# A change to a kernel

A Trainium2 kernel in raw Bass. Each change is traced through the code before it is run; then its result is given, and at the end why.

## The inputs

From the reference program:

~~~python
D_MODEL = 2048
BATCH = 1
SEQ = 256
DEPTH = 1
CHUNK = 64
Q_BLOCK = 128
SB_HEADS = 8
SB_HEAD_DIM = 128
D_SB = SB_HEADS * SB_HEAD_DIM
D_CONV = D_MODEL // 2
CONV_WIDTH = 31
D_FF = 4 * D_MODEL
EPS = 1e-6
IN_SPLITS = (D_SB, D_SB, D_SB, D_CONV, D_CONV, D_MODEL, D_MODEL)
D_IN = sum(IN_SPLITS)
MEM_LEN = 256
RMS_EPS = 1e-6
DN_HEAD_DIM = 128
DN_WIDTH = D_MODEL // 2
DN_HEADS = DN_WIDTH // DN_HEAD_DIM
DN_CONV = 4
DN_CHUNK = 64
RW_HEAD_DIM = 64
RW_WIDTH = D_MODEL - DN_WIDTH
RW_HEADS = RW_WIDTH // RW_HEAD_DIM
RW_DECAY_LORA = 64
RW_AAA_LORA = 64
RW_GATE_LORA = 128
RW_GN_EPS = 64e-5
DN_COLS = 4 * DN_WIDTH + 2 * DN_HEADS
RW_COLS = 3 * RW_WIDTH + RW_DECAY_LORA + RW_AAA_LORA + RW_GATE_LORA
IN_COLS = DN_COLS + RW_COLS
XA_HEADS = 4
XA_HEAD_DIM = 128
XA_WIDTH = XA_HEADS * XA_HEAD_DIM
FFN_HIDDEN = 4 * D_MODEL
_drawn_inputs = setup_inputs
def setup_inputs(seed=0):
    out = dict(first_inputs(seed))
    for name, value in second_inputs(seed + 1).items():
        if name != "x":
            out[name + "_2"] = value
    return out
def setup_inputs(seed=0):
    import zlib
    import numpy as np
    out = dict(_drawn_inputs(seed))
    spreads = {}
    factors = {'g_conv_ln': 3.865,
     'b_conv_ln': 4.654,
     'g_post_mix': 3.362,
     'g_pre_mlp': 3.772,
     'g_post_mlp': 4.06,
     'mix_norm_w_2': 4.854,
     'dn_norm_w_2': 64.0,
     'rw_w2_2': 64.0,
     'rw_a0_2': 5.393,
     'rw_a2_2': 5.964,
     'rw_k_k_2': 64.0,
     'rw_k_a_2': 8.0,
     'rw_ln_w_2': 175.908,
     'rw_ln_b_2': 200.0,
     'xa_norm_w_2': 42.911,
     'mem_norm_w_2': 43.053,
     'ffn_norm_w_2': 35.328,
     'final_norm_w_2': 21.082}
    for name, (base, spread) in spreads.items():
        noise = np.random.default_rng([zlib.crc32(name.encode()), seed]).standard_normal(out[name].shape)
        drawn = base * np.exp(spread * noise) if base else spread * noise
        out[name] = jnp.asarray(drawn.astype(out[name].dtype))
    for name, factor in factors.items():
        out[name] = (out[name] * factor).astype(out[name].dtype)
    return out
~~~

## The kernel

This version passes the check below. Parts that the changes do not touch are left out, as marked.

~~~python
from contextlib import ExitStack
import numpy as np
import concourse.bass as bass
from concourse import mybir
F32 = mybir.dt.float32
F32R = mybir.dt.float32r
ALU = mybir.AluOpType
ACT = mybir.ActivationFunctionType
AX = mybir.AxisListType
P = 128
T = 256
D = 2048
# ... lines 13 to 28 left out
    at, out = 0, {}
# ... lines 30 to 47 left out
    before = (i[:, None] < i[None, :]).astype(np.float32)
# ... lines 49 to 65 left out
        self.k0, self.x_from, self.bias, self.tiles, self.norm = k0, x_from, bias, tiles, norm
# ... lines 67 to 91 left out
    def at(self, name, r=0):
        return r * len(self.names) + self.names.index(name) + 1
    def done(self, ins, name, r=0):
# ... lines 95 to 103 left out
def build_program(nc, a, out):
    plan = Plan()
    ctx = ExitStack()
    with ctx:
        base = 16640
        top = [base]
        def at(name, shape, dt, offset=None):
            size = 4 * int(np.prod(shape[1:]))
            if offset is None:
                offset = top[0]
                top[0] += (size + 31) // 32 * 32
            return nc.alloc_sbuf_tensor_at(name, shape, dt, offset=offset)
        def sem(name):
            return ctx.enter_context(nc.semaphore(name))
# ... lines 118 to 144 left out
        p4 = ctx.enter_context(nc.psum_tensor("p4", [P, 4, 512], F32))
        ps = [p4[:, n] for n in range(4)]
# ... lines 147 to 203 left out
        def run_blocks(eng, n, unroll, body, after=None, each=None):
            whole = n // unroll
            if after is None and each is None and whole > 1:
                with eng.Fori(0, whole) as i:
                    for v in range(unroll):
                        body(i, v)
            else:
                for t in range(whole * unroll):
# ... lines 212 to 214 left out
            for v in range(n - whole * unroll):
                body(whole, v)
                if after:
                    after(whole * unroll + v)
        def wide(slab):
            return slab.rearrange("p (a b) n -> p a (b n)", b=2)
        def load_weights(sp, g, part=0):
# ... lines 222 to 234 left out
            def block(i, v):
                first = sp.snap(g.n0 + (i * g.unroll + v) * g.bw) if not isinstance(i, int) else g.n0 + (i * g.unroll + v) * g.bw
                for j in range(g.groups):
# ... lines 238 to 240 left out
                    sp.dma_start(wide(raw[:, slot]) if g.tokens else raw[:, slot],
                                 w[:, k:k + g.kg, bass.ds(first, g.bw)]).then_inc(raw_in[slot], 16)
# ... lines 243 to 248 left out
        def split_lo_one(dve, g, j):
            slot, turn, s = g.slab(0, 0, j)
            dve.wait_ge(hi_ready, s + 1)
            nc.vector.tensor_tensor(lo[:, slot], raw[:, slot], hi[:, slot].bitcast(F32), ALU.subtract).then_inc(lo_ready, 1)
# ... lines 253 to 260 left out
        def take_half(act, g, i, v):
# ... lines 262 to 269 left out
            else:
                for t in range(2):
                    c = g.bias + 2 * (i * g.unroll + v) + t
                    ins = nc.scalar.activation(half[:, t], pg[:, par, t, T:2 * T], ACT.Identity,
                                               bias=vec[:, bass.ds(c, 1)])
                ins.then_inc(half_out, 1)
        def gemm_act(act, g, after=None, follows=None, each=None, left=0, after_first=False):
# ... lines 277 to 288 left out
        def split_lo(dve, g, i, v, each=None, left=0):
            for j in range(g.groups - left):
# ... lines 291 to 293 left out
                nc.vector.tensor_tensor(lo[:, slot, :, wide_], raw[:, slot, :, wide_], hi[:, slot, :, wide_].bitcast(F32),
                                        ALU.subtract).then_inc(lo_ready, 1)
                if each:
                    each()
        def evacuate(dve, g, i, v):
# ... lines 299 to 301 left out
            if g.tokens:
                dve.wait_ge(slab_used, g.slab(i, v, g.groups - 1)[2] + 1 + RING)
                place = into[:, :, bass.ds(2 * t, 2), off:off + BW]
# ... lines 305 to 307 left out
                elif g.last and isinstance(t, int) and t == g.blocks - 1:
                    for tt, out_of in enumerate((acc_first, evacuated)):
                        nc.vector.tensor_tensor(place[:, tt], place[:, tt], sums[:, tt], ALU.add).then_inc(out_of, 1)
# ... lines 311 to 314 left out
            place = into[:, bass.ds(tile + 2 * t, g.tiles), off:off + T]
# ... lines 316 to 362 left out
            rest = into[:, bass.ds(tile + 2 * t, 2), T:2 * T]
            nc.vector.tensor_tensor(rest, sq[:, :, :], place.bitcast(F32), ALU.subtract).then_inc(evacuated, 1)
        def gemm_dve(dve, g, after=None, follows=None, each=None, left=0, ahead=None):
# ... lines 366 to 395 left out
        def gemm_pe(pe, g, after=None, x_tiles=None, of=None, each=None, begun=0):
# ... lines 397 to 458 left out
        def first_dve(dve, j):
            for k in range(4 * j, 4 * j + 4):
                dve.wait_ge(first_hi, k + 1)
                nc.vector.scalar_tensor_tensor(out=xb[:, k, T:2 * T], in0=resid[:, k], scalar=v1("g_pre_mix", k),
                                               in1=xb[:, k, 0:T].bitcast(F32), op0=ALU.mult,
                                               op1=ALU.subtract).then_inc(x_ready, 1)
# ... lines 465 to 475 left out
        def norm_root(act, n):
# ... lines 477 to 480 left out
            act_link(nc.scalar.activation(rs[:, :], ps[0][:, 0:T], ACT.Ln, scale=1.0 / D, bias=EPS))
# ... lines 482 to 506 left out
        def mem_dve(dve, k):
            dve.wait_ge(mem_hi, k + 1)
            nc.vector.scalar_tensor_tensor(out=xb[:, k, T:2 * T], in0=work[:, MEM + k, PAD:COLS], scalar=v2("mem_norm_w_2", k),
                                           in1=xb[:, k, 0:T].bitcast(F32), op0=ALU.mult,
                                           op1=ALU.subtract).then_inc(x_ready, 1)
        def mem_root_act(act):
            rs_mem = work[:, MEM_RS, PAD:COLS]
            act.wait_ge(mem_sum, DT + 1)
            act_link(nc.scalar.activation(rs_mem, ps[1][:, 0:T], ACT.Ln, scale=1.0 / D, bias=EPS))
            nc.scalar.activation(rs_mem, rs_mem, ACT.Exp, scale=-0.5).then_inc(mem_rs, 1)
        def mem_total(pe):
            pe.wait_ge(mem_sum, DT)
            nc.tensor.matmul(ps[1][:, 0:T], lhsT=const("ones"), rhs=work[:, MEM_SUM, PAD:COLS], start=True,
# ... lines 520 to 534 left out
        def norm_total(pe, n):
            pe.wait_ge(norm_used, DT * (n + 1))
            nc.tensor.matmul(ps[0][:, 0:T], lhsT=const("ones"), rhs=sq_sum[:, :], start=True, stop=True).then_inc(norm_sum, 1)
        xm = small[:, 120:136]
        token_tot, token_std, token_inv = small[:, 128:130], small[:, 136:138], small[:, 138:140]
        def warm(n):
            for _ in range(n):
                nc.tensor.matmul(ps[3][:, 0:T], lhsT=const("ones"), rhs=cst[:, 0:2], start=True, stop=True)
# ... lines 543 to 573 left out
        turned_bank = lambda q: p4[:, 2 * (q % 2):2 * (q % 2) + 2, :]
# ... lines 575 to 651 left out
        def gained_dve(dve, m, gain, k):
            dve.wait_ge(norm_hi, DT * m + k + 1)
            nc.vector.scalar_tensor_tensor(out=xa[:, k, T:2 * T], in0=resid[:, k], scalar=gain(k),
                                           in1=xa[:, k, 0:T].bitcast(F32), op0=ALU.mult,
                                           op1=ALU.subtract).then_inc(x_ready, 1)
# ... lines 657 to 663 left out
        def norm_pe(pe, n, k0=0, k1=DT):
            for k in range(k0, k1):
                pe.wait_ge(norm_sq, DT * n + k + 1)
                ins = nc.tensor.matmul(ps[0][:, 0:T], lhsT=const("ones"), rhs=sq[:, k % 2],
# ... lines 668 to 671 left out
        def norm_split_dve(dve, m, x, src, off, tile0, gain, x_tiles, tmp=half, k0=0, k1=DT):
            for k in range(k0, k1 + 1):
# ... lines 674 to 679 left out
                if k > k0:
                    dve.wait_ge(norm_hi, DT * m + k)
                    nc.vector.tensor_tensor(x[:, k - 1, T:2 * T], tmp[:, (k - 1) % 2],
                                            x[:, k - 1, 0:T].bitcast(F32), ALU.subtract).then_inc(x_ready, 1)
# ... lines 684 to 779 left out
        both = lambda name: const(name)[:, None, :].to_broadcast([P, 2, P])
        def att_pe(pe, m):
            h = m // 2
            if m % 2 == 0 and h > 0:
# ... lines 784 to 786 left out
                nc.tensor.matmul(ps[3][:, 0:P], lhsT=vt[:, 0], rhs=la[:, 0:P], start=True, stop=True)
                nc.tensor.matmul(ps[3][:, P:T], lhsT=vt[:, 0], rhs=la[:, P:T], start=True, stop=False)
                nc.tensor.matmul(ps[3][:, P:T], lhsT=vt[:, 1], rhs=la[:, T:3 * P], start=False,
# ... lines 790 to 792 left out
            if m % 2 == 0:
# ... lines 794 to 799 left out
                nc.tensor.matmul(ps[0][:, 0:T], lhsT=k[:, 0:P], rhs=q, start=True, stop=True)
                nc.tensor.matmul(ps[0][:, T:3 * P], lhsT=k[:, P:T], rhs=q[:, P:T], start=True,
                                 stop=True).then_inc(att_z, 1)
                nc.tensor.transpose(ps[2][:, 0:P], v[:, 0:P], const("ident"))
                nc.tensor.transpose(ps[2][:, P:T], v[:, P:T], const("ident")).then_inc(att_vp, 1)
            else:
                pe.wait_ge(att_sp, h + 1)
                nc.tensor.matmul(diag(ps[1][:, 0:3 * P]), lhsT=const("upto"), rhs=diag(la), start=True, stop=True)
                nc.tensor.matmul(ps[1][:, P:T], lhsT=const("upto"), rhs=la[:, P:T], start=True, stop=False)
                nc.tensor.matmul(ps[1][:, P:T], lhsT=const("ones"), rhs=la[:, T:3 * P], start=False,
                                 stop=True).then_inc(att_s, 1)
        def att_act(act, m):
            h = m // 2
            if m % 2 == 0 and h > 0:
                act.wait_ge(att_o, h)
                nc.scalar.activation(xb[:, h - 1, 0:T], ps[3][:, 0:T], ACT.Copy).then_inc(att_hi, 1)
            if h >= SB_H:
                return
            if m % 2 == 0:
# ... lines 819 to 821 left out
                nc.scalar.activation(vt[:, :, :], ps[2][:, 0:T].rearrange("p (a b) -> p a b", a=2),
# ... lines 823 to 830 left out
        def att_dve(dve, m):
            h = m // 2
            if m % 2 == 0 and h > 0:
                dve.wait_ge(att_hi, h)
                nc.vector.tensor_tensor(xb[:, h - 1, T:2 * T], ps[3][:, 0:T], xb[:, h - 1, 0:T].bitcast(F32),
                                        ALU.subtract).then_inc(att_lo, 1)
            if h >= SB_H:
                return
            if m % 2 == 0:
# ... lines 840 to 842 left out
                nc.vector.tensor_scalar(zs[:, :], ps[0][:, 0:3 * P], SB_D ** -0.5, None, ALU.mult).then_inc(att_zs, 1)
# ... lines 844 to 846 left out
                nc.vector.tensor_tensor(diag(la), diag(la), both("before"), ALU.mult).then_inc(att_sp, 1)
            else:
                dve.wait_ge(att_s, h + 1)
                dve_link(nc.vector.tensor_tensor(zs[:, :], zs[:, :], ps[1][:, 0:3 * P], ALU.subtract))
# ... lines 851 to 854 left out
        def ln_sum_pe(pe, c0, c1):
            pe.wait_ge(conv_done, 1)
            pe.wait_ge(att_zs, SB_H)
            for c in range(c0, c1):
                ins = nc.tensor.matmul(ps[0][:, 0:T], lhsT=const("ones"), rhs=work[:, TY + c, PAD:COLS],
# ... lines 860 to 862 left out
        def ln_pe(pe, m):
            if m == 2:
                pe.wait_ge(ln_sq, 1)
                for c in range(8):
                    ins = nc.tensor.matmul(ps[1][:, 0:T], lhsT=const("ones"), rhs=work[:, 16 + c, PAD:COLS],
                                           start=(c == 0), stop=(c == 7))
                ins.then_inc(ln_var, 1)
        def ln_act(act, m):
# ... lines 871 to 873 left out
            if m == 2:
                act.wait_ge(ln_var, 1)
                act_link(nc.scalar.activation(rs[:, :], ps[1][:, 0:T], ACT.Ln, scale=1.0 / CV, bias=EPS))
# ... lines 877 to 886 left out
        def ln_mid_dve(dve):
            dve.wait_ge(ln_sum, 1)
            nc.vector.scalar_tensor_tensor(out=conv_y, in0=ps[0][:, None, 0:T].to_broadcast([P, 8, T]),
                                           scalar=-1.0 / CV, in1=conv_y, op0=ALU.mult, op1=ALU.add).then_inc(ln_mid, 1)
        def ln_dve(dve, m):
# ... lines 892 to 905 left out
            if m == 6:
                dve.wait_ge(ln_hi, 1)
                nc.vector.tensor_tensor(xb[:, 8:16, T:2 * T], conv_y, xb[:, 8:16, 0:T].bitcast(F32),
                                        ALU.subtract).then_inc(x_ready, 16)
# ... lines 910 to 918 left out
        def merge_dve(dve, m):
            if m >= 1:
                dve.wait_ge(merged_hi, m)
                nc.vector.tensor_tensor(pair(xa, m - 1, T, 2 * T), pair(gates(TGS), m - 1),
                                        pair(xa, m - 1).bitcast(F32), ALU.subtract).then_inc(x_ready, 2)
            if m < 8:
                dve.wait_ge(evacuated, g_cvo.b0 + m + 3)
                nc.vector.tensor_tensor(pair(gates(TGS), m), pair(gates(TGS), m), pair(gates(TGC), m),
                                        ALU.add).then_inc(merged, 1)
        def last_slab(g):
            return g.s0 + g.blocks * g.groups - 1
        def blocks_out(eng, g):
            eng.wait_ge(evacuated, g.b0 + g.blocks + 2)
        def v2(name, i=0):
            c = NV1 + V2[name] + i
            return vec[:, c:c + 1]
        w2in = a["w_in_2"]
        DQ, DK, DV, DZ, RR, RK, RV, RL, RG, GA, GB = 0, 8, 16, 24, 32, 40, 48, 56, 57, 58, 59
        g_dn = Gemm(plan, "dn", w2in, D, 0, 1024, xa, "normed", (work, DQ, PAD), norm=4)
        g_gab = Gemm(plan, "gab", w2in, D, 4096, BW, xa, "normed", (work, GA, PAD), tiles=1, norm=4)
        g_vz = Gemm(plan, "dn vz", w2in, D, 1024, 3072, xa, "normed", (work, DK, PAD), norm=4)
        g_rl = Gemm(plan, "rw lora", w2in, D, 4112 + 3072, BW, xa, "normed", (work, RL, PAD), norm=4)
        g_rk = Gemm(plan, "rw k", w2in, D, 4112 + 1024, 1024, xa, "normed", (work, RK, PAD), norm=4)
        g_rr = Gemm(plan, "rw r", w2in, D, 4112, 1024, xa, "normed", (work, RR, PAD), norm=4)
        g_rv = Gemm(plan, "rw v", w2in, D, 4112 + 2048, 1024, xa, "normed", (work, RV, PAD), norm=4)
        g_oa = Gemm(plan, "w_out dn", a["w_out_2"], D // 2, 0, D, xb, "add", (resid, 0, 0))
        g_ob = Gemm(plan, "w_out rw", a["w_out_2"], D // 2, 0, D, xb, "add", (resid, 0, 0), x_from=8, k0=D // 2)
        g_xq = Gemm(plan, "xa_q", a["xa_wq_2"], D, 0, 512, xa, "normed", (work, 8, PAD), norm=5, single=range(2))
        g_xo = Gemm(plan, "xa_o", a["xa_wo_2"], 512, 0, D, xb, "add", (resid, 0, 0), single=range(8))
        ff2 = []
        for p in range(FF_PIECES):
            ff2 += [Gemm(plan, f"w1_{p}", a["ffn_w1_2"], D, p * D, D, xa, "relu2", (xb, 0, 0), norm=6),
                    Gemm(plan, f"w2_{p}", a["ffn_w2_2"], D, 0, D, xb, "tokens add", (acc, 0, PAD), k0=p * D)]
        def over(name, shape, region, byte):
            start = {"xa": xa_at, "xb": xb_at, "work": work_at}[region]
            return at(name, shape, F32, start + byte)
        masks = over("masks", [P, LEVELS, HALF], "work", 60 * COLS * 4)
        dnc = over("dnc", [P, 24, T], "xb", 0)
        slot = lambda name, n: over(name, [P, 8, P], "xb", 4096 * n)
        dn_at_, dn_n, dn_e, dn_v = (slot(f"dn_{x}", n) for n, x in ((0, "attn"), (1, "n"), (6, "e"), (7, "v")))
        dn_xx = over("dn_xx", [P, 2, 2, 4, HALF], "xb", 4096 * 2)
        dn_xt = slot("dn_xt", 3)
        dn_nm, dn_tt = (over(f"dn_{x}", [P, 8, HALF], "xb", 4096 * n) for n, x in ((4, "nm"), (5, "tt")))
        dn_eq = over("dn_eq", [P, 4, P], "xb", 4096 * 2)
        dn_v0 = over("dn_v0", [P, 4, P], "xb", 4096 * 6)
        dn_s1 = over("dn_s1", [P, 4, P], "xb", 4096 * 6 + 2048)
        dn_v1 = over("dn_v1", [P, 4, P], "xb", 4096 * 5)
        dn_k0 = sq[:, :, :].rearrange("p a (b c) -> p (a b) c", b=2)
        dn_sq = over("dn_sq", [P, 8, T], "xb", 0)
        dn_rr = over("dn_rr", [P, 8, T], "xb", 8192)
        dn_s8 = sq_sum
        shift_d = at("shift_d", [P, 2, T], F32)
        gt, gc, eg, nbeg = small[:, 0:32], small[:, 32:48], small[:, 48:64], small[:, 64:80]
        ea, rw_mid, fac, omka = small[:, 80:81], small[:, 81:97], small[:, 97:105], small[:, 105:113]
        al = small[0:2 * DN_H, 113:115]
        rw_c = over("rw_c", [P, 16, P + 1], "work", 8 * COLS * 4)
        rw_ep = over("rw_ep", [P, 16, P + 1], "work", 0)
        rw_em = over("rw_em", [P, 16, P + 1], "work", 16 * COLS * 4)
        rw_d = over("rw_d", [P, 8, T], "work", 24 * COLS * 4)
        rw_bn = rw_d
        rw_kf = over("rw_kf", [P, 8, T], "work", 0)
        rw_vt = over("rw_vt", [P, 8, 2, P], "work", 8 * COLS * 4)
        rw_bt = over("rw_bt", [P, 8, P], "work", 16 * COLS * 4)
        rw_kt = over("rw_kt", [P, 8, P], "work", 16 * COLS * 4 + 4096)
        rw_tt = over("rw_tt", [P, 8, HALF], "work", GA * COLS * 4)
        rw_kk = over("rw_kk", [P, 8, T], "xb", 16384)
        rw_a = over("rw_a", [P, 8, T], "xb", 16384 + 8192)
        rw_lw = [over("rw_lw0", [P, 512], "xb", 18432), over("rw_lw1", [P, 512], "xb", 22528)]
        rw_nm = [over(f"rw_nm{c}", [P, 8, HALF], "xa", 2048 * c) for c in range(2)]
        rw_rh = over("rw_rh", [P, 4, RW_D], "xa", 4096)
        rw_sa = [over(f"rw_sa{c}", [P, 4, RW_D], "xa", 5120 + 1024 * c) for c in range(2)]
        rw_st = over("rw_st", [P, 2, RW_D], "xa", 7168)
        rw_xx = over("rw_xx", [P, 2, 2, 4, HALF], "xa", 8192)
        rw_xt = over("rw_xt", [P, 8, P], "xa", 12288)
        rw_mat = {n: over("rw_" + n, [P, 8, P], "xa", 16384 + 4096 * i) for i, n in enumerate(("ba", "ka", "br", "kr"))}
        rw_g2 = over("rw_g2", [P, 1024], "xa", 20480)
        xs = over("xs", [P, 8, T], "work", 16 * COLS * 4)
        xp = over("xp", [P, 8, T], "work", 16 * COLS * 4 + 8192)
        xv = over("xv", [P, 4, 2, P], "work", 16 * COLS * 4 + 16384)
        inv_pe = [x + s_ for l in range(LEVELS) for x in ([f"t{l}", f"u{l}"] if l else ["t0"]) for s_ in "ab"]
        inv_dve = ["m0a", "m0b", "m1a", "u0a", "m1b", "u0b"]
        for l in range(1, LEVELS):
            inv_dve += ([f"m{l + 1}a", f"m{l + 1}b"] if l + 2 < LEVELS else []) + [f"u{l}a", f"u{l}b"]
        inv_act = [f"t{l}{s_}" for l in range(1, LEVELS) for s_ in "ab"] + ["xt"]
# ... lines 1003 to 1009 stand in the diff
            for l in range(LEVELS):
                for s_, (n, four) in FOUR.items():
                    if l < last:
                        (S.first if not l else S.pool or S.dve).wait(pe, f"m{l}{s_}", r)
                    if l:
                        S.dve.wait(pe, f"u{l - 1}{s_}", r)
                    for m in range(4):
                        if l == last:
                            ins = nc.tensor.matmul(half4(2 * n)[LOW, m], lhsT=upper[:, 4 * n + m], rhs=xx[LOW, n, 0, m],
                                                   start=True, stop=True)
                            continue
                        for h, o in swapped:
                            if l:
                                ins = nc.tensor.matmul(half4(2 * n)[o, m], lhsT=nm[l % len(nm)][h, 4 * n + m], rhs=xx[h, n, 0, m],
                                                       start=True, stop=True)
                            else:
                                ins = nc.tensor.matmul(half4(2 * n)[h, m], lhsT=nm[0][h, 4 * n + m], rhs=const("ident")[h, h],
                                                       start=True, stop=True)
                    S.pe.done(ins, f"t{l}{s_}", r)
                yield
                if not l:
                    continue
                for s_, (n, four) in FOUR.items():
# ... lines 1033 to 1047 stand in the diff
            yield
            for l in range(1, LEVELS):
                h = slice(0, P) if l + 1 < LEVELS else LOW
                for s_, (n, four) in FOUR.items():
                    S.pe.wait(act, f"t{l}{s_}", r)
                    if l > 1:
                        S.pe.wait(act, f"u{l - 1}{s_}", r)
                    S.act.done(nc.scalar.activation(tt[h, four], half4(2 * n)[h], ACT.Copy), f"t{l}{s_}", r)
                if l + 1 == LEVELS:
                    S.dve.wait(act, f"u{l - 1}b", r)
                    for h, o in swapped:
                        ins = nc.scalar.activation(xt[h, :, h].rearrange("p (n m) c -> p n m c", n=2), xx[o, :, 1], ACT.Copy)
                    S.act.done(ins, "xt", r)
                yield
                yield
        mask = lambda l: masks[:, l, None, :].to_broadcast([P, 4, HALF])
        eye = masks[:, LEVELS - 1, None, :].to_broadcast([P, 4, HALF])
        def inverse_m0_dve(S, r, n_, nm):
            for s_, (n, four) in FOUR.items():
                S.first.done(nc.vector.tensor_tensor(nm[0][:, four], n_[:, four, LOW], mask(0), ALU.mult), f"m0{s_}", r)
        def inverse_x0_dve(dve, S, r, nm, xx):
            S.first.wait(dve, "m0b", r)
            for h, o in swapped:
                ins = nc.vector.tensor_tensor(xx[o, :, 1], masks[h, LEVELS - 1, None, None, :].to_broadcast([HALF, 2, 4, HALF]),
                                              nm[0][h].rearrange("p (n m) c -> p n m c", n=2), ALU.subtract)
            dve_link(ins)
        def inverse_first_dve(dve, S, r, xx):
            for s_, (n, four) in FOUR.items():
                S.pe.wait(dve, f"t0{s_}", r)
                S.dve.done(nc.vector.tensor_tensor(xx[:, n, 0], eye, half4(2 * n), ALU.subtract), f"u0{s_}", r)
        def inverse_dve(dve, S, r, n_, nm, xx, xt, begun=False):
            last = LEVELS - 1
            if begun:
                yield
            for l in range(1 if begun else 0, LEVELS):
                for s_, (n, four) in FOUR.items():
                    S.pe.wait(dve, f"t{l}{s_}", r)
                    if l + 1 < last and not S.pool:
                        S.dve.done(nc.vector.tensor_tensor(nm[0][:, four], n_[:, four, LOW], mask(l + 1), ALU.mult),
                                   f"m{l + 1}{s_}", r)
                    if not l:
                        S.dve.done(nc.vector.tensor_tensor(xx[:, n, 0], eye, half4(2 * n), ALU.subtract), f"u0{s_}", r)
                yield
                if not l:
                    continue
                for s_, (n, four) in FOUR.items():
# ... lines 1094 to 1102 stand in the diff
            def __init__(self, name, pe, dve, act, pool=None):
                self.pool = Steps(sem(f"{name}_pool"), pool) if pool else None
                self.pe, self.dve, self.act = (Steps(sem(f"{name}_{e}"), x) for e, x in
                                               (("pe", pe), ("dve", dve), ("act", act)))
                self.first = self.dve
        all4 = p4[:, :, :].rearrange("p a (b c) -> p (a b) c", b=2)
        dn_tap, dn_acc, dn_sig, dn_silu = [sem("dn_" + n) for n in ("tap", "acc", "sig", "silu")]
        z_sig, z_done = sem("z_sig"), sem("z_done")
        dn_block = lambda m: g_dn.b0 + m if m < g_dn.blocks else g_vz.b0 + m - g_dn.blocks
        conv_at = lambda m: {10: 22, 11: 18}.get(m, 2 * m)
        def silu_dve(dve, m):
            pair = slice(2 * m, 2 * m + 2)
            dve.wait_ge(dn_sig, m + 1)
            nc.vector.tensor_tensor(work[:, pair, PAD:COLS], work[:, pair, PAD:COLS],
                                    dnc[:, conv_at(m):conv_at(m) + 2], ALU.mult).then_inc(dn_silu, 1)
        def conv_dve(dve, m):
            dve.wait_ge(dn_tap, m + 1)
            for j in range(1, 4):
                for c in (2 * m, 2 * m + 1):
                    acc = dnc[:, conv_at(m) + c % 2]
                    x = work[:, c, PAD - 3 + j:PAD - 3 + j + T]
                    ins = nc.vector.scalar_tensor_tensor(out=acc, in0=x, scalar=v2("dn_conv_w_2", 24 * j + c),
                                                         in1=acc, op0=ALU.mult, op1=ALU.add)
                    if j < 3:
                        seq["dve"] += 1
                        ins.then_inc(dve_seq, 1)
                if j < 3:
                    dve.wait_ge(dve_seq, seq["dve"])
            ins.then_inc(dn_acc, 1)
        def tap_act(act, m):
            act.wait_ge(evacuated, dn_block(m) + 3)
            if m == 11:
                act.wait_ge(dn_silu, 10)
            for c in (2 * m, 2 * m + 1):
                ins = nc.scalar.activation(dnc[:, conv_at(m) + c % 2], work[:, c, PAD - 3:PAD - 3 + T], ACT.Copy,
                                           scale=v2("dn_conv_w_2", c))
            ins.then_inc(dn_tap, 1)
        def conv_act(act, m):
            act.wait_ge(dn_acc, m + 1)
            pair = slice(2 * m, 2 * m + 2)
            nc.scalar.activation(work[:, pair, PAD:COLS], dnc[:, conv_at(m):conv_at(m) + 2], ACT.Sigmoid).then_inc(dn_sig, 1)
        z_pair = lambda v: work[:, DZ + 2 * v:DZ + 2 * v + 2, PAD:COLS]
        def z_act(act, v):
            act.wait_ge(evacuated, dn_block(12 + v) + 3)
            if v:
                act.wait_ge(z_done, v)
            nc.scalar.activation(shift_d[:, :, :], z_pair(v), ACT.Sigmoid).then_inc(z_sig, 1)
        def z_dve(dve, v):
            dve.wait_ge(z_sig, v + 1)
            nc.vector.tensor_tensor(z_pair(v), z_pair(v), shift_d[:, :, :], ALU.mult).then_inc(z_done, 1)
        def vz_dve(dve, v):
            if 1 <= v <= 8:
                silu_dve(dve, 3 + v)
            if v < 8:
                conv_dve(dve, 4 + v)
            if v >= 9:
                z_dve(dve, v - 9)
        def vz_act(act, v):
            if 1 <= v <= 8:
                conv_act(act, 3 + v)
            if v in (2, 3, 4):
                l2_square(act, v - 2)
            if v < 8:
                tap_act(act, 4 + v)
            if v == 4:
                l2_square(act, 3)
            if v >= 9:
                z_act(act, v - 9)
        L2 = Trio("l2", ["sum"], ["done"], ["sq0", "sq1", "ln", "root"])
        GT = Trio("gates2", ["t", "gc"], ["dt", "soft", "g", "t", "gc", "nbeg"], ["beta", "ln", "ea", "eg"])
        l2_rn = work[:, RV:RV + 8, PAD:COLS]
        l2_sq = lambda h: work[:, RR + 2 * h:RR + 2 * h + 2, PAD:COLS]
        def l2_square(act, pair):
            act.wait_ge(dn_silu, pair + 5)
            for h in (2 * pair, 2 * pair + 1):
                ins = nc.scalar.activation(l2_sq(h), work[:, DQ + h:DQ + h + 9:8, PAD:COLS], ACT.Square)
            L2.act.done(ins, f"sq{pair % 2}", pair // 2)
        def l2_sum(pe, b):
            L2.act.wait(pe, "sq1", b)
            for n in range(4):
                ins = nc.tensor.matmul(ps[n].rearrange("p (a b) -> p a b", a=2), lhsT=const("ones"), rhs=l2_sq(4 * b + n),
# ... lines 1184 to 1201 left out
        def gates_act(act):
# ... lines 1203 to 1212 left out
            GT.act.done(nc.scalar.activation(eg, ps[3][:, 0:16], ACT.Exp), "eg")
# ... lines 1214 to 1220 left out
        def gates_dve(dve):
# ... lines 1222 to 1232 left out
            turned = ps[2][:, 0:80].rearrange("p (n x) -> p n x", n=2)[:, :, 0:32].rearrange("p n (c h) -> p n c h", c=2)
# ... lines 1234 to 1237 left out
            GT.dve.done(nc.vector.tensor_copy(gc, ps[3][:, 0:16]), "gc")
# ... lines 1239 to 1244 left out
        def gates_pe(pe):
# ... lines 1246 to 1248 left out
            for c in range(2):
                for n, x in enumerate((s8, gb)):
                    o = 32 * n + 16 * c
                    ins = nc.tensor.transpose(ps[2][:, o:o + 16], x[:, c * P:(c + 1) * P],
# ... lines 1253 to 1256 left out
            GT.pe.done(nc.tensor.matmul(ps[3][:, 0:16], lhsT=const("incl"), rhs=gt[:, 0:16], start=True, stop=True), "gc")
# ... lines 1258 to 1268 left out
        quad = lambda n: p4[:, n:n + 2, :].rearrange("p a (b c) -> p (a b) c", b=4)
# ... lines 1270 to 1272 left out
        def dn_pe(pe, r):
            H = 4 * r
            q2 = lambda base, n: p4[:, base + n // 4, (n % 4) * P:(n % 4 + 1) * P]
# ... lines 1276 to 1311 left out
            yield from inverse_pe(pe, DN, r, dn_n[LOW, :, HIGH], [dn_nm], dn_xx, dn_tt)
            DN.act.wait(pe, "xt", r)
# ... lines 1314 to 1334 left out
            for hh in range(4):
                o = lambda c: p4[:, hh // 2, (hh % 2) * T + c * P:(hh % 2) * T + (c + 1) * P]
# ... lines 1337 to 1341 left out
        def dn_act(act, r):
# ... lines 1343 to 1366 left out
            four = lambda n: ps[n].rearrange("p (b c) -> p b c", b=4)
            for name, bank, to in (("v0", 0, dn_v0), ("s1", 1, dn_s1), ("v1", 3, dn_v1)):
                DN.pe.wait(act, name, r)
                DN.act.done(nc.scalar.activation(to[:, :, :], four(bank), ACT.Copy), name, r)
# ... lines 1371 to 1374 left out
        def dn_dve(dve, r):
            H = 4 * r
            if not r:
                dve_link(nc.vector.memset(dn_xt[HIGH, :, LOW], 0.0))
# ... lines 1379 to 1387 left out
            nc.vector.tensor_tensor(dn_n[LOW], dn_n[LOW], quad(2)[LOW], ALU.mult)
            DN.dve.done(nc.vector.tensor_tensor(dn_n[HIGH, :, LOW], dn_n[HIGH, :, HIGH], quad(2)[HIGH, :, HIGH], ALU.mult),
# ... lines 1390 to 1416 left out
            DN.dve.done(nc.vector.tensor_copy(work[:, DQ + H:DQ + H + 4, PAD:COLS],
                                              p4[:, 0:2, :].rearrange("p a (b c) -> p (a b) c", b=2)), "o", r)
# ... lines 1419 to 1452 left out
        def dn_lo_dve(dve):
            DF.act.wait(dve, "hi")
            DF.dve.done(nc.vector.tensor_tensor(xb[:, 0:8, T:2 * T], dn_o, xb[:, 0:8, 0:T].bitcast(F32), ALU.subtract), "lo")
# ... lines 1456 to 1478 left out
        def shift_dve(dve, g, first, shifted, m):
            dve.wait_ge(evacuated, g.b0 + m + 3)
            t0 = first + 2 * m
            dve_link(nc.vector.tensor_tensor(shift_d[:, :, :], work[:, t0:t0 + 2, PAD - 1:COLS - 1],
                                             work[:, t0:t0 + 2, PAD:COLS], ALU.subtract))
# ... lines 1484 to 1499 left out
        def rwp_pe(pe):
# ... lines 1501 to 1523 left out
            for n, src in enumerate((rw_a, rw_k)):
                for j in range(8):
                    ins = nc.tensor.transpose(p4[:, 2 * n + j // 4, (j % 4) * P:(j % 4 + 1) * P], src[:, j, 0:P],
# ... lines 1527 to 1585 left out
        def rwp_dve(dve):
# ... lines 1587 to 1601 left out
            RP.dve.done(nc.vector.tensor_tensor(rw_c[:, :, :], rw_c[:, :, :], rw_mid[:, :, None].to_broadcast([P, 16, P + 1]),
                                                ALU.subtract), "sc")
# ... lines 1604 to 1644 left out
        rw_up = [x[LOW].rearrange("p a (b c) -> p (a b) c", c=HALF) for x in (sq, half)]
# ... lines 1646 to 1655 left out
        def mat(pe, i, r):
            name, left, right = MATS[i]
            for hh, c in by_half:
                n, j, hb = unit(hh, c), 2 * r + hh // 2, 64 * (hh % 2)
                L, R = left[hb:hb + 64, j, c * P:(c + 1) * P], right[hb:hb + 64, j, c * P:(c + 1) * P]
                bank = mat_banks(i)[:, n // 4] if i or r else p4[:, 2 + n // 4]
# ... lines 1662 to 1669 left out
        halves = (LOW, HIGH)
# ... lines 1671 to 1690 left out
        def tail_pe(pe, r):
            br = rw_mat["br"]
            RW.act.wait(pe, "xt", r)
# ... lines 1694 to 1782 left out
        def ba_act(act, r, upper):
            ba, q = rw_mat["ba"], pgq(1) if r else quad(2)
            if not upper:
# ... lines 1786 to 1789 left out
                RM.act.done(nc.scalar.activation(ba[:, :, LOW], q[:, :, LOW], ACT.Copy), "ba", r)
            else:
                if r >= 2:
                    RW.pe.wait(act, f"t{LEVELS - 1}b", r - 2)
                RM.act.done(nc.scalar.activation(rw_up[r % 2], q[LOW, :, HIGH], ACT.Copy), "up", r)
# ... lines 1795 to 1842 left out
        def rw_dve(dve, r):
            masked = lambda name: (lambda o, i, p_, c_: nc.vector.tensor_tensor(
                o, i, const(name)[p_, None, c_].to_broadcast([64, 8, c_.stop - c_.start]), ALU.mult))
            if r:
                RW.act.wait(dve, "xt", r - 1)
# ... lines 1848 to 1867 left out
        def rw_pool(pool, r):
            if not r:
                pool.wait_ge(slab_used, last_slab(g_rv) + RING)
                for z in (rw_mat["ka"], rw_xt):
                    ins = nc.gpsimd.memset(z[HIGH, :, LOW], 0.0)
# ... lines 1873 to 1875 left out
            for l in range(1, LEVELS - 1):
                if l == 2 and not r:
                    RW.pool.wait(pool, "m1b", r)
                    pool.wait_ge(slab_used, last_slab(g_rv) + 1 + RING)
                    for m in ("br", "kr"):
                        ins = nc.gpsimd.memset(rw_mat[m][HIGH, :, LOW], 0.0)
                    ins.then_inc(zeroed, 1)
                    pool.wait_ge(zeroed, 2)
                for s_, (n, four) in FOUR.items():
# ... lines 1885 to 1890 left out
                    RW.pool.done(nc.gpsimd.tensor_tensor(rw_nm[l % 2][:, four], rw_mat["ba"][:, four, LOW], mask(l),
# ... lines 1892 to 1923 left out
        def rwn_dve(dve):
# ... lines 1925 to 1944 left out
            RN.dve.done(nc.vector.tensor_tensor(xb[:, 8:16, T:2 * T], rw_r, xb[:, 8:16, 0:T].bitcast(F32), ALU.subtract),
# ... lines 1946 to 1949 left out
        four = lambda q: slice(4 * q, 4 * q + 4)
        two = lambda h: slice(2 * h, 2 * h + 2)
# ... lines 1952 to 1960 left out
        def values_pe(pe):
            for n in range(8):
                ins = nc.tensor.transpose(p4[:, 2 + n // 4, (n % 4) * P:(n % 4 + 1) * P], chunk(4 + n // 2, n % 2),
# ... lines 1964 to 2045 left out
        def xat_max(dve, q):
            XA_.pe.wait(dve, f"s{q}")
            dve_link(nc.vector.tensor_reduce(xm[:, four(q)], all4[:, four(q)], AX.X, ALU.max))
            XA_.dve.done(nc.vector.tensor_scalar(xm[:, four(q)], xm[:, four(q)], -XA_D ** -0.5, None, ALU.mult), f"nmax{q}")
# ... lines 2050 to 2058 left out
        def xat_lo(dve, h):
            XA_.act.wait(dve, f"hi{h}")
            XA_.dve.done(nc.vector.tensor_tensor(xb[:, h, T:2 * T], xo_psum(h), xb[:, h, 0:T].bitcast(F32),
                                                 ALU.subtract), f"lo{h}")
# ... lines 2063 to 2255 left out
        def _(dve):
# ... lines 2257 to 2264 left out
            def first_norm():
                yield from fold_steps(dve, 0, 0)
                yield from skip(11)
                for k in range(DT + 2):
                    if k >= 2:
                        dve.wait_ge(norm_hi, k - 1)
                        nc.vector.tensor_tensor(xa[:, k - 2, T:2 * T], x_tmp[:, k % 2], xa[:, k - 2, 0:T].bitcast(F32),
                                                ALU.subtract).then_inc(x_ready, 1)
# ... lines 2273 to 2406 left out
        def _(pe):
# ... lines 2408 to 2413 left out
            for _ in range(11):
                nc.tensor.matmul(ps[3][:, 0:T], lhsT=half[:, 0, 0:P], rhs=half[:, 1], start=True, stop=True)
# ... lines 2416 to 2506 left out
~~~

## The check

Each version is built for the chip and then run in the instruction-level simulator with its race detector on. The run must end, and the outputs must be finite and agree with the reference within bounds. A version can fail by a data race, a semaphore race, a deadlock, NaN or inf, wrong values, a read of memory that it has not written, or a refusal by the build. The simulator fills memory that was never written with NaN and refuses most reads of bytes that still belong to an earlier tile.

## Change 1, to the kernel above

~~~diff
--- before.py
+++ after.py
@@ -1003,7 +1003,17 @@
         FOUR = {"a": (0, slice(0, 4)), "b": (1, slice(4, 8))}
         LOW, HIGH = slice(0, HALF), slice(HALF, P)
         half4 = lambda n: ps[n][:, 0:T].rearrange("p (b c) -> p b c", b=4)
-        pair4 = lambda n: p4[:, 2 * n:2 * n + 2, T:2 * T].rearrange("p x (b c) -> p x b c", b=4)
+        upper4 = lambda n: ps[2 * n][:, T:2 * T].rearrange("p (b c) -> p b c", b=4)
+        update = lambda n: ps[2 * n][:, T:2 * T].rearrange("p (x b c) -> p x b c", x=2, b=4)
+        def alternate(x, l, odd):
+            return x.rearrange("p (b e s) -> p b e s", e=2, s=1 << l)[:, :, odd]
+        def blocks_of(x, l):
+            return x.rearrange("p (b s) -> p b s", s=1 << l)
+        def both_alternate(xx, n, l):
+            run = 1 << l
+            whole = xx[:, n]
+            return bass.AP(tensor=whole.tensor, offset=whole.offset,
+                           ap=[[4 * T, P], [T + run, 2], [2 * run, T // (2 * run)], [1, run]])
         swapped = ((LOW, HIGH), (HIGH, LOW))
         def inverse_pe(pe, S, r, upper, nm, xx, tt):
             last = LEVELS - 1
@@ -1033,15 +1043,15 @@
                     S.act.wait(pe, f"t{l}{s_}", r)
                     for m in range(4):
                         if l == last:
-                            ins = nc.tensor.matmul(half4(2 * n + 1)[LOW, m], lhsT=tt[LOW, 4 * n + m], rhs=xx[LOW, n, 1, m],
+                            ins = nc.tensor.matmul(upper4(n)[LOW, m], lhsT=tt[LOW, 4 * n + m], rhs=xx[LOW, n, 1, m],
                                                    start=True, stop=True)
                             continue
                         for h, o in swapped:
-                            nc.tensor.matmul(pair4(n)[h, 0, m], lhsT=xx[o, n, 1, m], rhs=tt[o, 4 * n + m],
-                                             start=True, stop=True)
+                            nc.tensor.matmul(blocks_of(update(n)[h, 0, m], l), lhsT=xx[o, n, 1, m],
+                                             rhs=alternate(tt[o, 4 * n + m], l, 0), start=True, stop=True)
                         for h, o in swapped:
-                            ins = nc.tensor.matmul(pair4(n)[o, 1, m], lhsT=tt[o, 4 * n + m], rhs=xx[o, n, 1, m],
-                                                   start=True, stop=True)
+                            ins = nc.tensor.matmul(blocks_of(update(n)[o, 1, m], l), lhsT=tt[o, 4 * n + m],
+                                                   rhs=alternate(xx[o, n, 1, m], l, 1), start=True, stop=True)
                     S.pe.done(ins, f"u{l}{s_}", r)
                 yield
         def inverse_act(act, S, r, xx, tt, xt):
@@ -1094,9 +1104,11 @@
                     S.dve.wait(dve, f"u{l - 1}{s_}", r)
                     S.pe.wait(dve, f"u{l}{s_}", r)
                     if l < last:
-                        ins = nc.vector.tensor_tensor(xx[:, n], xx[:, n], pair4(n), ALU.subtract)
+                        x = both_alternate(xx, n, l)
+                        ins = nc.vector.tensor_tensor(x, x, update(n).rearrange("p x b (q s) -> p x (b q) s", s=1 << l),
+                                                      ALU.subtract)
                     else:
-                        ins = nc.vector.tensor_scalar(xt[LOW, four, HIGH], half4(2 * n + 1)[LOW], -1.0, None, ALU.mult)
+                        ins = nc.vector.tensor_scalar(xt[LOW, four, HIGH], upper4(n)[LOW], -1.0, None, ALU.mult)
                     S.dve.done(ins, f"u{l}{s_}", r)
                 yield
         class Trio:
~~~

### Trace

1. Hunks, in order.
 - Hunk 1 replaces `pair4` (banks 2n and 2n+1, columns T:2T) with `upper4(n)` and `update(n)`, both in bank 2n, columns T:2T. It adds `alternate`, `blocks_of` and `both_alternate`.
 - Hunk 2 writes the last-level product to `upper4(n)[LOW, m]`. At lower levels only even column blocks of `tt` and odd column blocks of `xx[.., 1, ..]` go through the array, into `update(n)`.
 - Hunk 3 makes the DVE subtract only those blocks, and read the last product from `upper4(n)`.
 - No semaphore, step name or wait changes.

2. Sizes. `T` = 256 and `ps[n].rearrange("p (b c) -> p b c", b=4)` over 0:T pairs with `[P, 4, HALF]` operands, so HALF = 64. Masks 0 to LEVELS-2 serve runs of 1, 2, 4 and so on within 64, and mask LEVELS-1 is the identity. The halves join at the last level, so LEVELS = 7 fits: partial levels are l = 1..5 and the last is 6.

3. Do the matmul shapes agree? `update(n)` splits 256 columns with x=2, b=4, giving c = 32. `update(n)[h,0,m]` is therefore [64, 32].
 - l=1: `blocks_of` gives [64, 16, 2]; `alternate` of a 64-wide row gives b=16, s=2. Equal.
 - l=3: [64, 4, 8] on both sides.
 - l=5: [64, 1, 32] on both sides.
 The slots of x and m start at 128x + 32m, disjoint, and end at column 255 of the upper half. Everything stays inside one 2 KiB bank.

4. Does `both_alternate` address the right elements? `dn_xx` and `rw_xx` are `[P, 2, 2, 4, HALF]`, a row of 1024 elements, and the partition step is `4 * T` = 1024, exactly one row.
 - x=0 starts at 0 with step 2·run, so it names even blocks.
 - x=1 starts at T + run, so it names odd blocks.
 - The highest element is T + run + (T − 2·run) + run − 1 = 2T − 1 = 511, inside the `xx[:, n]` slice.
 Since 64 is a multiple of 2·run, no block straddles two m. The later dims step only within the partition, as the Trainium skill's SBUF page requires.

5. Does the DVE pair match? The PSUM view `p x b (q s) -> p x (b q) s` is [128, 2, 128/s, s]. At l=1 that is [128, 2, 64, 2]; at l=5 it is [128, 2, 4, 32]. `x` has T/(2·run) = 64 and 4 blocks for the same levels. Merging b and q is legal because b steps 32 = q·s. There are three free dims per operand, within the `s3s3d3_tt` layout of three 3-D patterns. One tensor input is in PSUM, and output and in0 are the same pattern, so the in-place update names each element once.

6. Are the skipped blocks really zero? The last level uses `upper` as rows LOW, columns HIGH, so the stored matrix is upper and its transpose N is lower. The initial X is `eye` minus that transpose, lower; `xx[.., 1]` starts as identity minus `nm[0]`, the transpose, in the opposite half.
 - At level l, N_l couples odd row blocks to even column blocks, and X is block diagonal of size 2^l.
 - XNX therefore has nonzero columns only in even blocks. That is x=0, whose columns come from `alternate(tt, l, 0)`.
 - Its transpose has nonzero columns only in odd blocks. That is x=1, from `alternate(xx, l, 1)`.
 The dropped columns subtracted zero before. Reversed parity would have been a wrong-value fault, but the parities agree.

7. Could a stale or unwritten PSUM word be read? Each l writes both halves, both x, all m and all 32 columns before `S.pe.done(ins, f"u{l}{s_}", r)`. At the last level PE writes LOW for four m and DVE reads `upper4(n)[LOW]`, the same set. Every matmul is a one-instruction group with start and stop, so a cleared bit in the bank cannot spoil an accumulation here.

8. Can PE write bank 0 while another engine reads it inside one inverse?
 - l=1: PE t1a writes 0:T after `S.dve.wait(pe, f"u{l - 1}{s_}", r)`. ACT copies t1a; PE u1a follows `S.act.wait(pe, f"t{l}{s_}", r)`.
 - DVE then reads the upper half, and t2a waits for u1a. At l=5 the chain is the same.
 - l=6: t6a waits u5a, u6a waits ACT's t6a copy, and DVE waits u6a.
 Group b lives in bank 2 with its own names, so the handoffs in each group's bank are ordered.

9. After the last level the DVE reads banks 0 and 2, formerly 1 and 3. Could the next PE work enter bank 0 first? `DN.act.wait(pe, "xt", r)` covers u5b, not u6. The following lines of `dn_pe` and `tail_pe`, including waits on u6, are left out. For the next DN round t0 waits m0 on `S.first`, which defaults to the DVE, but RW's assignment is left out. No printed line shows a premature write.

10. PE against itself: at l=1, m=0 the x=0 product for LOW reads rows HIGH, while the x=1 product for LOW reads rows LOW. Both now write bank 2n, LOW partitions; formerly they had different banks. The Trainium skill's PSUM page warns that two row tiles writing one bank × quadrant at once collide on silicon and that software must keep them apart. Nothing printed separates these two matmuls. Their columns are disjoint (0:32 and 128:160 of the upper half), so no bytes overlap, and MATMULs complete in program order. Whether the simulator's race detector models this array-tile conflict is not shown. This remains a real hardware concern and the main risk.

11. Weighing: shapes, addressing, parity and in-round handoffs close. The riskiest access is x=1 sharing bank 2n with x=0; its disjoint columns close only the byte-overlap part, the row-tile conflict stays open. Second is the unseen work after u6. The forecast is a pass, with a bank conflict as the likeliest alternative.

Verdict before the run: it passes the check (chance of passing: 62 in 100).

### Result

The version failed with a data race.

~~~text
PsumBankConflict: PSUM bank conflict (core 0): PE WRITE(p4) and the earlier PE WRITE(p4) both use PSUM bank 4, partitions 64-95, and nothing orders them: the earlier instruction is PE instruction #8227 and engine PE is only synchronized with PE instructions through #8201. PSUM collision: two Tensor Engine matmuls from different row tiles (stationary operands at SBUF partitions 0 and 64, tiling mode 64x64) write the same PSUM bank quadrant (partitions 64-127 and 64-127) without ordering. The PE array runs different row tiles of one tiling mode concurrently; on trn2 this is NRT error 1004 (PSUM_COLLISION) at 4 or more fp32 columns per matmul and silently wrong sums at 1-2 columns.
Prior Instruction I-19553 :  PE Matmult out=[dt.float32@p4_set+131328:[[2048, 64], [1, 32]]] in=[dt.float32@dn_tt_76_set:[[512, 64], [4, 16], [1, 2]], dt.float32@dn_xx_73_set+256:[[1024, 64], [1, 64]]] start_tensor_calc=True stop_tensor_calc=True tile_size=(64, 64) tile_position=(0, 64) 
Current Instruction I-19554 :  PE Matmult out=[dt.float32@p4_set+131456:[[2048, 64], [1, 32]]] in=[dt.float32@dn_xx_73_set+65794:[[1024, 64], [4, 16], [1, 2]], dt.float32@dn_tt_76_set+32768:[[512, 64], [1, 64]]] start_tensor_calc=True stop_tensor_calc=True tile_size=(64, 64) tile_position=(64, 64) 
~~~

## Trying a fix

Step 10 found it. I-19553 and I-19554 are the l=1, m=0 products of `update(0)`, x=0 and x=1, from row tiles 0 and 64 into HIGH of bank 4. Each x needs its own bank again. `upper4` likewise returns to bank 2n+1.

~~~diff
--- before.py
+++ after.py
@@ -1004,6 +1004,6 @@
         LOW, HIGH = slice(0, HALF), slice(HALF, P)
         half4 = lambda n: ps[n][:, 0:T].rearrange("p (b c) -> p b c", b=4)
-        upper4 = lambda n: ps[2 * n][:, T:2 * T].rearrange("p (b c) -> p b c", b=4)
-        update = lambda n: ps[2 * n][:, T:2 * T].rearrange("p (x b c) -> p x b c", x=2, b=4)
+        upper4 = lambda n: ps[2 * n + 1][:, T:2 * T].rearrange("p (b c) -> p b c", b=4)
+        update = lambda n: p4[:, 2 * n:2 * n + 2, T:T + P].rearrange("p x (b c) -> p x b c", b=4)
         def alternate(x, l, odd):
             return x.rearrange("p (b e s) -> p b e s", e=2, s=1 << l)[:, :, odd]
~~~

Within a level, bank 2n then takes only products whose row and output halves differ, and bank 2n+1 only those where they agree. The view keeps shape [128, 2, 4, 32], so matmuls and the subtract still match. The last product uses the bank of the passing version, in its upper columns. What remains is the half-column arithmetic, untested because the race came first; the trace's parity argument supports it. Chance of passing: 90 in 100.

The patched version passed the check.

The pass confirms that splitting `update` over banks 2n and 2n+1 cures the fault; the patched version was not run on a chip. It gives up only the single-bank packing. The `upper4` hunk rests on a guess about left-out lines and was not tested alone. The forecast's "only products whose row and output halves differ" holds for bank 2n at l = 1 to 5; `t0` and the last `t` product use matching halves.

## Why change 1 failed

The rule that decides the case stands in the Trainium skill's PSUM page and in the message, which agree: matmuls from different row tiles of one tiling mode may not write one bank and quadrant unordered, disjoint columns included. The passing kernel's `pair4` kept to it by giving x=0 bank 2n and x=1 bank 2n+1. A chip could be harmed: each product is 32 fp32 columns wide, and error 1004 is measured at four or more (this kernel on a chip: not run).

The trace in hindsight. Step 10 had the cause and then discounted it. Its words "Whether the simulator's race detector models this array-tile conflict is not shown" left a rule violation that it had already found to hang on what the simulator models, and the verdict was a pass, although step 10 called it "the main risk", step 11 kept "a bank conflict as the likeliest alternative" and step 10 itself had found that "Nothing printed separates these two matmuls".

"MATMULs complete in program order" was no relief, because the PSUM page makes row tiles the exception that software must order. Disjoint columns were none either: that page records collisions by bank and quadrant, not by address.

Step 3's "Everything stays inside one 2 KiB bank" met the deciding fact as a legality check. Comparing `update` with `pair4`, and then the row half of each `lhsT` with the output half, would have settled it. Step 10's LOW pair is real but comes later; the HIGH pair is adjacent across the two loops.

Step 9's worry about the last product in banks 0 and 2 is neither confirmed nor refuted by the patched version, which moves that product back to banks 1 and 3.

To carry over. When matmul outputs are packed into fewer PSUM banks, list for each bank and quadrant the row tile of every stationary operand; writes from two row tiles of one tiling mode with nothing ordering them can collide, even on disjoint columns.
